# A change to a kernel

A Trainium2 kernel in Tile. Each change is traced through the code before it is run; then its result is given, and at the end why.

## The inputs

From the reference program:

~~~python
D_MODEL = 2048
BATCH = 1
SEQ = 256
DEPTH = 2
HEAD_DIM = 128
FOX_HEADS = D_MODEL // (2 * HEAD_DIM)
NSA_HEADS = D_MODEL // (2 * HEAD_DIM)
NSA_GROUP_SIZE = 4
NSA_KV_GROUPS = NSA_HEADS // NSA_GROUP_SIZE
FOX_W = FOX_HEADS * HEAD_DIM
NSA_W = NSA_HEADS * HEAD_DIM
NSA_KV_W = NSA_KV_GROUPS * HEAD_DIM
ROPE_DIM = HEAD_DIM // 4
ROPE_THETA = 500000.0
CMP_LEN = 32
CMP_STRIDE = 16
CMP_HIDDEN = 256
SLC_LEN = 64
SLC_TOP = 16
WINDOW = 512
FOX_Q_BLOCK = 128
NSA_Q_BLOCK = 64
FFN_HIDDEN = ((8 * D_MODEL + 3 * 256 - 1) // (3 * 256)) * 256
EPS = 1e-6
NEG_INF = -1e30
FORCE_SCORE = 1e6
IN_SIZES = [FOX_W, FOX_W, FOX_W, FOX_HEADS, NSA_W,
            NSA_KV_W, NSA_KV_W, NSA_KV_W, NSA_KV_W, NSA_KV_W, NSA_KV_W,
            NSA_HEADS * 3, D_MODEL, D_MODEL]
IN_W = sum(IN_SIZES)
kernel_name = "fox_nsa_parallel_hybrid"
_drawn_inputs = setup_inputs
def setup_inputs(seed: int = 0) -> dict:
    key = jax.random.key(seed)
    ks = jax.random.split(key, 24)
    f32 = jnp.float32
    def w(k, shape, fan_in):
        return jax.random.normal(k, shape, f32) * (fan_in ** -0.5)
    def gain(k):
        return 1.0 + 0.02 * jax.random.normal(k, (DEPTH, D_MODEL), f32)
    L = DEPTH
    return {
        "x": jax.random.normal(ks[0], (BATCH, SEQ, D_MODEL), f32),
        "norm_mix_pre": gain(ks[1]),
        "norm_mix_post": gain(ks[2]),
        "norm_ffn_pre": gain(ks[3]),
        "norm_ffn_post": gain(ks[4]),
        "w_in": w(ks[5], (L, D_MODEL, IN_W), D_MODEL),
        "fox_forget_bias": jax.random.uniform(ks[6], (L, FOX_HEADS), f32, 1.0, 4.0),
        "cmp_k_pe": 0.1 * jax.random.normal(ks[7], (L, CMP_LEN, HEAD_DIM), f32),
        "cmp_k_w1": w(ks[8], (L, CMP_LEN * HEAD_DIM, CMP_HIDDEN), CMP_LEN * HEAD_DIM),
        "cmp_k_w2": w(ks[9], (L, CMP_HIDDEN, HEAD_DIM), CMP_HIDDEN),
        "cmp_v_pe": 0.1 * jax.random.normal(ks[10], (L, CMP_LEN, HEAD_DIM), f32),
        "cmp_v_w1": w(ks[11], (L, CMP_LEN * HEAD_DIM, CMP_HIDDEN), CMP_LEN * HEAD_DIM),
        "cmp_v_w2": w(ks[12], (L, CMP_HIDDEN, HEAD_DIM), CMP_HIDDEN),
        "w_up_fox": w(ks[13], (L, FOX_W, D_MODEL), FOX_W),
        "w_up_nsa": w(ks[14], (L, NSA_W, D_MODEL), NSA_W),
        "w_out": w(ks[15], (L, D_MODEL, D_MODEL), D_MODEL),
        "w_ffn_gate": w(ks[16], (L, D_MODEL, FFN_HIDDEN), D_MODEL),
        "w_ffn_up": w(ks[17], (L, D_MODEL, FFN_HIDDEN), D_MODEL),
        "w_ffn_down": w(ks[18], (L, FFN_HIDDEN, D_MODEL), FFN_HIDDEN),
    }
def setup_inputs(seed=0):
    import zlib
    import numpy as np
    out = dict(_drawn_inputs(seed))
    spreads = {}
    factors = {'norm_ffn_post': 3.556, 'cmp_k_pe': 4.977}
    for name, (base, spread) in spreads.items():
        noise = np.random.default_rng([zlib.crc32(name.encode()), seed]).standard_normal(out[name].shape)
        drawn = base * np.exp(spread * noise) if base else spread * noise
        out[name] = __import__('jax').numpy.asarray(drawn.astype(out[name].dtype))
    for name, factor in factors.items():
        out[name] = (out[name] * factor).astype(out[name].dtype)
    return out
~~~

## The kernel

This version passes the check below. Parts that the changes do not touch are left out, as marked.

~~~python
import math
from collections import deque
from contextlib import ExitStack
import numpy as np
import concourse.bass as bass
import concourse.tile as tile
from concourse import mybir
from concourse._compat import with_exitstack
F32 = mybir.dt.float32
F32R = mybir.dt.float32r
BF16 = mybir.dt.bfloat16
I32 = mybir.dt.int32
AF = mybir.ActivationFunctionType
OP = mybir.AluOpType
AX = mybir.AxisListType
DEPTH, SEQ, DM = 2, 256, 2048
HD = 128
FH, NH, NG, HG = 8, 8, 2, 4
FOXW = FH * HD
FFN = 5632
IN_W = 9760
ROPE = 32
CL, CS, CHID = 32, 16, 256
NC = (SEQ - CL) // CS + 1
THETA = 500000.0
EPS = 1e-6
NEG = -1e30
SCALE = HD ** -0.5
C_FQ, C_FK, C_FV, C_FF = 0, 1024, 2048, 3072
C_NQ, C_NKC, C_NVC, C_NKS, C_NVS, C_NKW, C_NVW = 3080, 4104, 4360, 4616, 4872, 5128, 5384
C_NG, C_GF, C_GN = 5640, 5664, 7712
KT = DM // 128
FFN_PARTS = ((0, 6), (6, 11))
SEVEN = 2
SLOTS = 37
RAWS = 5
LAG = (3, 4)
KEPT = (1, 1)
ROOM_OUT = 10
ROOM_DOWN = 10
def host_consts():
    parts, at = [], {}
    pos = 0
    def put(name, a):
        nonlocal pos
        full = np.zeros((128, a.shape[1]), np.float32)
        full[: a.shape[0]] = a
        at[name] = (pos, a.shape[0], a.shape[1])
        parts.append(full)
        pos += a.shape[1]
    f = np.float32
# ... lines 52 to 56 left out
    def table(p):
        ang = p.astype(f)[:, None] * inv[None, :]
        c, s = np.cos(ang).astype(f), np.sin(ang).astype(f)
        return np.concatenate([c, c], 1), np.concatenate([-s, s], 1)
# ... lines 61 to 67 left out
    put("csin", s)
    cm = np.full((128, 2, 16), 2 * NEG, f)
    for t in range(2):
        cm[:, t, :NC] = np.where(end[None, :] <= (i + 128 * t)[:, None], 0.0, NEG)
# ... lines 72 to 81 left out
CONSTS, AT = host_consts()
@with_exitstack
def trunk(ctx: ExitStack, tc: tile.TileContext, I: dict, consts: bass.AP, out: bass.AP):
    nc = tc.nc
    cp = ctx.enter_context(tc.tile_pool(name="cp", bufs=1))
    sp = ctx.enter_context(tc.tile_pool(name="sp", bufs=2))
    rp = ctx.enter_context(tc.tile_pool(name="rp", bufs=RAWS))
    S = ctx.enter_context(tc.tile_pool(name="S", bufs=SLOTS))
    banks = [ctx.enter_context(tc.tile_pool(name=f"b{i}", bufs=1, space=bass.MemoryType.PSUM)) for i in range(8)]
    dp = ctx.enter_context(tc.tile_pool(name="dp", bufs=1, space=bass.MemoryType.DRAM))
    ctx.enter_context(tc.manual_schedule())
    act, dve, pool, pe = nc.scalar, nc.vector, nc.gpsimd, nc.tensor
    def slot(shape, dt, name):
        return S.tile(shape, dt, tag="s", name=name)
    stage = {}
    def open_stage(name):
        stage["guard"] = tc.tile_pool(name=name, bufs=2, side="right")
        stage["pool"] = stage["guard"].__enter__()
    def close_stage():
        stage.pop("guard").__exit__(None, None, None)
        del stage["pool"]
    def small(shape, dt, name, bufs=2):
        return sp.tile(shape, dt, tag=name, name=name, bufs=bufs)
    def staged(shape, dt, name, bufs=2):
        return stage["pool"].tile(shape, dt, tag=name, name=name, bufs=bufs)
    use = {"main": deque(range(4)), "side": deque(range(4, 8))}
    def bank(i, name):
        return banks[i].tile([128, 512], F32, tag="b", name=name)
    def next_bank(kind, name):
        i = use[kind].popleft()
        use[kind].append(i)
        return bank(i, name)
    def main_ps(name):
        return next_bank("main", name)
    def side_ps(name):
        return next_bank("side", name)
    def f32(ap):
        return ap.bitcast(F32)
    def copy(eng, o, i, scale=None):
        if eng is act:
            act.activation(o, i, AF.Copy, scale=1.0 if scale is None else scale)
        elif scale is None:
            dve.tensor_copy(o, i)
        else:
            dve.tensor_scalar(o, i, scale, None, op0=OP.mult)
    def split(hi, lo, src, scale=None):
        copy(act, hi, src, scale)
        if scale is None:
            dve.tensor_tensor(lo, src, f32(hi), op=OP.subtract)
        else:
            dve.scalar_tensor_tensor(lo, src, scale, f32(hi), op0=OP.mult, op1=OP.subtract)
    x_in = I["x"][0]
    def load_x(src, ts=(0, 1)):
        xs = [[None, None], [None, None]]
        for t in ts:
            for i in range(2):
                xs[t][i] = slot([128, 1024], F32, f"x{t}{i}")
                nc.sync.dma_start(xs[t][i], src[t * 128:(t + 1) * 128, i * 1024:(i + 1) * 1024])
        return xs
    gp = slot([128, 2, 128], F32, "gp")
    gst, pst = gp[:64, 0], gp[:, 1]
    ct = cp.tile([128, consts.shape[1]], F32, name="ct")
    warm = cp.tile([128, 2], F32, name="warm")
    minus_half = warm[:, 0:1]
    dve.memset(minus_half, -0.5)
    for k, nm in enumerate(("norm_mix_pre", "norm_ffn_pre")):
        nc.scalar.dma_start(gst[k * 32:(k + 1) * 32, :], I[nm].rearrange("l (k p) -> (l k) p", p=128))
    nc.sync.dma_start(ct[:, 0:128], consts[:, 0:128])
    copy(act, warm[:, 1:2], minus_half)
    x_first = load_x(x_in, (0,))
    def cst(name):
        o, r, n = AT[name]
        return ct[:r, o:o + n]
    ident, tri = cst("ident"), cst("tri")
    ones = tri[:, 127:128].to_broadcast([128, 128])
    fb = cp.tile([128, DEPTH, 8], F32, name="fb")
    identb = cp.tile([128, 128], BF16, name="identb")
    masks = cp.tile([128, 288], BF16, name="masks")
    rows = cst("rows")
    def late_gen():
        nc.scalar.dma_start(ct[:, 128:], consts[:, 128:])
        for k, nm in enumerate(("cmp_k_pe", "cmp_v_pe")):
            nc.scalar.dma_start(pst[k * 64:(k + 1) * 64, :], I[nm].rearrange("l p d -> (l p) d"))
        b = I["fox_forget_bias"]
        nc.scalar.dma_start(fb.rearrange("p l h -> p (l h)"),
                            bass.AP(tensor=b.tensor, offset=b.offset, ap=[[0, 128], [1, DEPTH * 8]]))
        for _ in range(6):
# ... lines 169 to 173 left out
        dve.tensor_copy(peT, tp[:, 0:128])
        yield
    gT = cp.tile([128, 64], F32, name="gT")
    peT = cp.tile([128, 128], F32, name="peT")
    junk = cp.tile([128, 512], BF16, name="junk")
    units = []
    def stream(w, k0, nk, c0, n, per=2):
        ids = []
        for k in range(k0, k0 + nk, per):
            ids.append(len(units))
            units.append({"src": (w, k, c0), "per": per, "n": n})
        return ids
    st = {"raw": 0, "split": 0, "done": 0, "seen": 0, "calls": 0}
    def emit_raw(i):
        u = units[i]
        (w, k, c0), per, n = u["src"], u["per"], u["n"]
        t = rp.tile([128, 1024], F32, tag="raw", name="raw")
        u["raw"] = t[:, :per * n].rearrange("p (k n) -> p k n", k=per)
        nc.sync.dma_start(u["raw"], w[k * 128:(k + per) * 128, c0:c0 + n].rearrange("(k p) n -> p k n", p=128))
    def split_sums(g, u):
        def parts(src):
            hi, lo = slot([128, 2, 512], F32R, "wh"), slot([128, 2, 512], F32R, "wl")
            copy(act, hi, src)
            return hi, lo
        def low(hi, lo, src):
            dve.tensor_tensor(lo, src, f32(hi), op=OP.subtract)
        rg, ru = g.pop("raw"), u.pop("raw")
        gh, gl = parts(rg)
        q = slot([128, 2, 512], F32R, "wq")
        copy(act, q[:, 0], ru[:, 1])
        low(gh, gl, rg)
        low(q[:, 0], q[:, 1], ru[:, 1])
        dve.tensor_tensor(ru[:, 1], ru[:, 1], ru[:, 0], op=OP.subtract)
        dve.tensor_tensor(ru[:, 0], ru[:, 0], rg[:, 0], op=OP.subtract)
        xh, xl = parts(ru)
        dve.tensor_tensor(rg[:, 0], ru[:, 1], rg[:, 0], op=OP.add)
        dve.tensor_tensor(rg[:, 1], rg[:, 1], rg[:, 0], op=OP.subtract)
        yh, yl = parts(rg)
        low(xh, xl, ru)
        low(yh, yl, rg)
        g["right"] = [(h[:, i], l[:, i]) for h, l, i in
                      ((gh, gl, 0), (gh, gl, 1), (q[:, 0:1], q[:, 1:2], 0), (yh, yl, 1),
                       (xh, xl, 0), (yh, yl, 0), (xh, xl, 1))]
    def emit_split(i):
        u = units[i]
        while st["raw"] < min(i + RAWS, len(units)):
            emit_raw(st["raw"])
            st["raw"] += 1
        if "block" in u:
            split_sums(u, units[u["block"]])
            return 2
        hi = slot([128, u["per"], u["n"]], F32R, "wh")
        lo = slot([128, u["per"], u["n"]], F32R, "wl")
        split(hi, lo, u.pop("raw"))
        u["hi"], u["lo"] = hi, lo
        return 1
    room = {"ahead": 4, "units": 8, "slow": False}
    def budget(units_alive, ahead=4):
        room["units"], room["ahead"] = units_alive, ahead
    def ensure(i):
        st["seen"] = max(st["seen"], i + 1)
        until = min(st["seen"] + room["ahead"], st["done"] + room["units"], st["split"] + (2 if st["split"] < 24 else 1))
        st["calls"] += 1
        if room["slow"] and st["calls"] % 2:
            until = 0
        while st["split"] < min(max(i + 1, until), len(units)):
            st["split"] += emit_split(st["split"])
    def finish(i):
        st["done"] = i + 1
        units[i]["hi"] = units[i]["lo"] = units[i]["right"] = None
    side = deque()
    waiting = deque()
    width = {"n": 2}
    def step(g):
        try:
            next(g)
            return True
        except StopIteration:
            return False
    def pump(n=1):
        for _ in range(n):
            while len(side) < width["n"] and waiting:
                side.append(waiting.popleft())
            if not side:
                return
            g = side.popleft()
            if step(g):
                side.append(g)
    def drain():
        while side or waiting:
            pump()
    class Once:
        def __init__(self, g):
            self.g, self.have, self.over = g, set(), False
        def __iter__(self):
            return self
        def __next__(self):
            try:
                self.have.add(next(self.g))
            except StopIteration:
                self.over = True
                raise
        def need(self, key):
            while key not in self.have and not self.over:
                step(self)
    def part(ids, ps, lhs, u, j, t, n, before=None):
        nk = units[u]["per"]
        last = len(ids) - 1
        for jj in range(nk):
            kt = j * nk + jj
            if before is not None:
                before(t, kt)
            ah, al = lhs(t, kt)
            hi, lo = units[u]["hi"][:, jj, :], units[u]["lo"][:, jj, :]
            first, end = j == 0 and jj == 0, j == last and jj == nk - 1
            pe.matmul(ps[t][:, :n], ah, hi, start=first, stop=False)
            pe.matmul(ps[t][:, :n], ah, lo, start=False, stop=False)
            pe.matmul(ps[t][:, :n], al, hi, start=False, stop=end)
    def chunk(ids, lhs, evac, before=None, skew=0, head=0, on_t0=None, beside=None,
              after=None):
        n = units[ids[0]]["n"]
        ps = [main_ps(f"acc{t}") for t in range(2)]
        groups, j = [], 0
        while j < len(ids):
            size = head if j == 0 and head else skew if skew and j == len(ids) - skew else 1
            groups.append(range(j, j + size))
            j += size
        for gi, g in enumerate(groups):
            for t in range(2):
                for j in g:
                    ensure(ids[j])
                    part(ids, ps, lhs, ids[j], j, t, n, before)
                    if t:
                        finish(ids[j])
                        if beside is not None:
                            step(beside)
                        if after is not None:
                            after(j)
                    pump()
                if gi == len(groups) - 1:
                    evac(t, ps[t][:, :n])
                    if t == 0 and on_t0 is not None:
                        on_t0()
    def product(ps, left, right, first, last):
        (ah, al), (bh, bl) = left, right
        pe.matmul(ps, ah, bh, start=first, stop=False)
        pe.matmul(ps, ah, bl, start=False, stop=False)
        pe.matmul(ps, al, bh, start=False, stop=last)
    def square_chunk(pairs, lhs, sums, between, evac):
        use["side"] = deque([7])
        ps = {i: bank(b, f"acc{i}") for i, b in ((1, 2), (5, 0), (6, 1), (7, 6), (2, 4), (4, 5), (3, 3))}
        for p, (g, u) in enumerate(pairs[:SEVEN]):
            k1, k2 = 2 * p, 2 * p + 1
            left = {1: lhs(0, k1), 2: lhs(0, k2), 4: lhs(1, k2)}
            left.update({f: sums(i, p) for i, f in enumerate((5, 6, 7, 3))})
            for n, f in enumerate((5, 6, 7, 2, 4, 1, 3)):
                if n % 2 == 0:
                    ensure(u)
                product(ps[f], left[f], units[g]["right"][f - 1], p == 0, p == SEVEN - 1 and f in (1, 5, 6, 7))
            finish(g)
            finish(u)
        between(ps)
        use["side"] = deque([7, 1, 6, 0])
        ps[8] = bank(2, "acc8")
        last = len(pairs) - 1
        for p in range(SEVEN, last + 1):
            for i, u in enumerate(pairs[p]):
                for t in range(2):
                    if p < last or units[u].get("hi") is None:
                        ensure(u)
                    f = ((2, 4), (3, 8))[i][t]
                    for jj in range(2):
                        b = units[u]["hi"][:, jj, :], units[u]["lo"][:, jj, :]
                        product(ps[f], lhs(t, 2 * p + jj), b, f == 8 and p == SEVEN and jj == 0, p == last and jj == 1)
                    if t:
                        finish(u)
                    pump()
                    if p == last:
                        evac(t, i, ps[f])
        use["side"], use["main"] = deque([7, 6, 4, 5]), deque(range(4))
    def transpose4(dst, srcs):
        for j, s in enumerate(srcs):
            pe.transpose(dst[:, j * 128:(j + 1) * 128], s, ident)
    def rstd_of(ss, name):
        a = small([128, 8], F32, "nw", 4)
        r = small([128, 2], F32, name, 4)
        tt, ts = pool.tensor_tensor, pool.tensor_scalar
        tt(a[:, 0:2], ss[:, 0:2], ss[:, 2:4], op=OP.add)
        tt(a[:, 2:3], a[:, 0:1], a[:, 1:2], op=OP.add)
        ts(a[:, 3:4], a[:, 2:3], 1.0 / DM, EPS, op0=OP.mult, op1=OP.add)
        tt(a[:, 4:5], a[:, 3:4], minus_half, op=OP.pow)
        tt(a[:, 5:6], a[:, 4:5], a[:, 4:5], op=OP.mult)
        tt(a[:, 6:7], a[:, 5:6], a[:, 3:4], op=OP.mult)
        ts(a[:, 7:8], a[:, 6:7], -0.5, 1.5, op0=OP.mult, op1=OP.add)
        tt(r[:, 0:1], a[:, 4:5], a[:, 7:8], op=OP.mult)
        ts(r[:, 1:2], r[:, 0:1], SCALE, None, op0=OP.mult)
        return r
    def rope(x, heads, cos, sin, rows=128):
        h = ROPE // 2
        ta = small([128, 8, ROPE], F32, "ropea", 1)
        tb = small([128, 8, ROPE], F32, "ropeb", 1)
        a, b = ta[:rows, :heads], tb[:rows, :heads]
        pool.tensor_tensor(a, x[:, :, 0:ROPE], cos[:, None, :].to_broadcast([rows, heads, ROPE]), op=OP.mult)
        pool.tensor_tensor(b[:, :, 0:h], x[:, :, h:ROPE],
                           sin[:, None, 0:h].to_broadcast([rows, heads, h]), op=OP.mult)
        pool.tensor_tensor(b[:, :, h:ROPE], x[:, :, 0:h],
                           sin[:, None, h:ROPE].to_broadcast([rows, heads, h]), op=OP.mult)
        pool.tensor_tensor(x[:, :, 0:ROPE], a, b, op=OP.add)
    def to_aT(aT, t, c, x, gcol):
        tp = side_ps("tp")
        transpose4(tp, [x[:, j * 128:(j + 1) * 128] for j in range(4)])
        a = slot([128, 4, 2, 128], F32R, "aT")
        g = [gT[:, gcol + 4 * c + j:gcol + 4 * c + j + 1] for j in range(4)]
        src = [tp[:, j * 128:(j + 1) * 128] for j in range(4)]
        for j in range(4):
            copy(act, a[:, j, 0, :], src[j], g[j])
        for j in range(4):
            dve.scalar_tensor_tensor(a[:, j, 1, :], src[j], g[j], f32(a[:, j, 0, :]), op0=OP.mult, op1=OP.subtract)
        aT[t][c] = a
    def start_gen(t, xs, aT, rs, gcol):
# ... lines 394 to 398 left out
        def rows(c):
            return xs[t][c // 2][:, (c % 2) * 512:(c % 2) * 512 + 512]
# ... lines 401 to 408 left out
    def turn_gen(t, yg, ssy, xs, aT, rs, gcol, keep, lag):
# ... lines 410 to 412 left out
        def half(v, c):
            return v[t][c // 2][:, (c % 2) * 512:(c % 2) * 512 + 512]
        def add(c):
            dve.scalar_tensor_tensor(half(xs, c), half(yg, c), ry[:, 0:1], half(xs, c), op0=OP.mult, op1=OP.add)
        add(0)
        add(1)
        for _ in range(lag[t]):
# ... lines 420 to 428 left out
        for _ in range(KEPT[t]):
# ... lines 430 to 432 left out
    def end_gen(t, yg, ssy, xs):
        ry = rstd_of(ssy, "ry")
        for c in range(4):
            v = slice((c % 2) * 512, (c % 2) * 512 + 512)
            x, y = xs[t][c // 2][:, v], yg[t][c // 2][:, v]
            dve.scalar_tensor_tensor(x, y, ry[:, 0:1], x, op0=OP.mult, op1=OP.add)
            nc.sync.dma_start(out[0, t * 128:(t + 1) * 128, c * 512:(c + 1) * 512], x)
        yield "end"
    def sum_evac(yg, ssy, gb, c, partial):
        v = slice((c % 2) * 512, (c % 2) * 512 + 512)
        def go(t, p):
            y = yg[t][c // 2][:, v]
            if partial:
                dve.tensor_tensor(y, p, y, op=OP.add)
                p = y
            act.activation(junk, p, AF.Square, accum_out=ssy[t][:, c:c + 1])
            dve.tensor_tensor(y, p, gb[c // 2][:, v], op=OP.mult)
        return go
    def gain_rows(v):
        gb = [slot([128, 1024], F32, f"gb{i}") for i in range(2)]
        for i in range(2):
            nc.sync.dma_start(gb[i], bass.AP(tensor=v.tensor, offset=v.offset + i * 1024,
                                             ap=[[0, 128], [1, 1024]]))
        return gb
    def softmax(dst, src, nm, sm):
        act.activation(dst, src, AF.Exp, bias=nm, accum_out=sm)
    def pv(o, v, p, first, last, cols):
        (vh, vl), (ph, pl) = v, p
        pe.matmul(o[:, cols], vh, ph, start=first, stop=False)
        pe.matmul(o[:, cols], vh, pl, start=False, stop=False)
        pe.matmul(o[:, cols], vl, ph, start=False, stop=last)
    def qk(o, q, k, more):
        (qh, ql), (kh, kl) = q, k
        pe.matmul(o, qh, kh, start=True, stop=False)
        pe.matmul(o, qh, kl, start=False, stop=False)
        pe.matmul(o, ql, kh, start=False, stop=not more)
    def store_o(oT, h, o):
        if h % 2 == 0:
            oT[h // 2] = slot([128, 2, 2, 256], F32R, "oT")
        t = oT[h // 2]
        split(t[:, h % 2, 0, :], t[:, h % 2, 1, :], o[:, :256])
    def fox_head(L, h):
# ... lines 475 to 495 left out
        P = slot([128, 384], F32, "P")
# ... lines 497 to 505 left out
        PT = slot([128, 2, 384], F32R, "PT")
# ... lines 507 to 516 left out
    def nsa_head(L, h):
# ... lines 518 to 541 left out
        P = slot([128, 800], F32, "nP")
# ... lines 543 to 545 left out
        for t, b, src, at, n in pieces:
# ... lines 547 to 552 left out
        for t, b, src, at, n in pieces:
# ... lines 554 to 562 left out
        PA = slot([128, 2, 512], F32R, "PA")
        split(PA[:, 0, :], PA[:, 1, :], ta)
        PB = slot([128, 2, 512], F32R, "PB")
        PC = PB[:, :, 256:512]
# ... lines 567 to 591 left out
        src = bass.AP(tensor=tp.tensor, offset=tp.offset,
                      ap=[list(tp.ap[0]), [1, CL], [256, NG], [CS, NC]])
# ... lines 594 to 632 left out
        act.activation(w, w, AF.Exp, scale=-2.0 * math.sqrt(2.0 / math.pi))
# ... lines 634 to 636 left out
        for _ in range(4):
# ... lines 638 to 679 left out
    def gates_gen(L, l):
# ... lines 681 to 698 left out
        for _ in range(4):
# ... lines 700 to 702 left out
        pe.matmul(pc[:104, 128:256], lf[:, 0], ones, start=True, stop=False)
        pe.matmul(pc[:104, 128:256], lf[:, 1], tri, start=False, stop=True)
        C = staged([128, 2, 256], F32R, "C", 1)
        hi = staged([128, 256], F32R, "Chi", 1)
        for k in range(2):
            copy(act, C[:, k, :], rows[:, 9 - k:10 - k].to_broadcast([128, 256]))
            b = 64 * k
            dve.tensor_copy(C[b:b + 8, k, :], pc[b:b + 8, 0:256])
            dve.tensor_copy(hi[b + 32:b + 40], pc[b + 32:b + 40, 0:256])
            dve.tensor_tensor(C[b + 32:b + 40, k, :], pc[b + 32:b + 40, 0:256], f32(hi[b + 32:b + 40]), op=OP.subtract)
        L["C"] = C
        yield
    def plan(l):
        w = I["w_in"][l]
        P = {}
        P["nsa"] = [(c, stream(w, 0, KT, C_FF + 432 * c, 432)) for c in (2, 3, 4, 5, 0, 1)]
        P["fox"] = []
        for i, c in enumerate((0, 1, 2, 3, 4, 5)):
            if i >= 2:
                P["fox"].append((c, stream(w, 0, KT, 512 * c, 512)))
                continue
            ids = [[], []]
            for k in range(8):
                ids[0] += stream(w, 2 * k, 2, 512 * c, 512)
                ids[1] += stream(I["cmp_v_w1" if i else "cmp_k_w1"][l], 4 * k, 4, 0, CHID, 4)
            P["fox"].append((c, ids[0]))
            P[f"cmp{i}"] = ids[1]
# ... lines 730 to 734 left out
        P["out"] = [stream(I["w_out"][l], 0, KT, 512 * c, 512) for c in range(4)]
        P["ffn"], P["down"] = [], []
        for c0, c1 in FFN_PARTS:
            for c in range(c0, c1):
                if c < 2:
                    a = stream(I["w_ffn_gate"][l], 0, KT, 512 * c, 512)
                    P["ffn"].append((a, stream(I["w_ffn_up"][l], 0, KT, 512 * c, 512)))
                    continue
                pairs = []
                for k in range(0, KT, 2):
                    pairs.append([stream(I[nm][l], k, 2, 512 * c, 512)[0] for nm in ("w_ffn_gate", "w_ffn_up")])
                    if k < 2 * SEVEN:
                        units[pairs[-1][0]]["block"] = pairs[-1][1]
                P["ffn"].append(pairs)
            P["down"].append([stream(I["w_ffn_down"][l], 4 * c0, 4 * (c1 - c0), 512 * c, 512) for c in range(4)])
        return P
    segs = [("ff", C_FF, 8), ("nq", C_NQ, 1024), ("kc", C_NKC, 512), ("ks", C_NKS, 256), ("vs", C_NVS, 256),
            ("kw", C_NKW, 256), ("vw", C_NVW, 256), ("ng", C_NG, 24)]
    def run_layer(l, P, aT, rs, turns, x_src, x_mid, x_next):
        def lhs_a(t, kt):
            a = aT[t][kt // 4]
            return a[:, kt % 4, 0, :], a[:, kt % 4, 1, :]
        def wait_a(t, kt):
            if turns[t] is not None:
                turns[t].need(kt // 4)
            if t and kt == 4:
                budget(8)
        open_stage(f"mix{l}")
        L = {"bl": {}, "ch": {}, "onsa": {}, "ofox": {}, "ps": {}}
        L["kT"] = [staged([128, 2, 528], F32R, "kT") for g in range(NG)]
        nq = L["nq"] = [slot([128, 1024], F32, f"nq{t}") for t in range(2)]
        L["kcvc"] = slot([128, 2, 512], F32, "kcvc")
        L["kskw"] = slot([128, 2, 512], F32, "kskw")
        nv = L["nv"] = [slot([128, 2, 512], F32R, f"nv{t}") for t in range(2)]
        sg = L["sg"] = staged([128, 2, 32], F32, "sg")
        def nsa_evac(c):
            lo, hi = C_FF + 432 * c, C_FF + 432 * (c + 1)
            def go(t, p):
                if turns[t] is not None:
                    turns[t].need("rs")
                eng = act if t == 0 else dve
                r = rs[t][:, 0:1]
                for nm, at, n in segs:
                    a, b = max(at, lo), min(at + n, hi)
                    if a >= b:
                        continue
                    src, o = p[:, a - lo:b - lo], slice(a - at, b - at)
                    if nm == "ff":
                        copy(eng, sg[:, t, 0:8][:, o], src, r)
                    elif nm == "ng":
                        copy(eng, sg[:, t, 8:32][:, o], src, r)
                    elif nm == "nq":
                        copy(eng, nq[t][:, o], src, rs[t][:, 1:2])
                    elif nm == "kc":
                        copy(eng, L["kcvc"][:, t, o], src, r)
                    elif nm in ("ks", "kw"):
                        k = 0 if nm == "ks" else 256
                        copy(eng, L["kskw"][:, t, k + o.start:k + o.stop], src, r)
                    else:
                        k = 0 if nm == "vs" else 256
                        o = slice(k + o.start, k + o.stop)
                        split(nv[t][:, 0, o], nv[t][:, 1, o], src, r)
            return go
        width["n"] = 2
        for i, (c, ids) in enumerate(P["nsa"]):
# ... lines 800 to 810 left out
            head = 0 if i else 8 if l else 4
            chunk(ids, lhs_a, nsa_evac(c), before=None if i else wait_a, head=head)
            if i == 1:
                L["w2"] = staged([128, 2, 2, 128], F32, "w2", 1)
# ... lines 815 to 829 left out
        def fox_evac(c):
            o = slice((c % 2) * 512, (c % 2) * 512 + 512)
            def go(t, p):
                eng = act if t == 0 else dve
                if c < 2:
                    copy(eng, fq[t][:, o], p, rs[t][:, 1:2])
                elif c < 4:
                    copy(eng, fk[t][:, o], p, rs[t][:, 0:1])
                else:
                    v = fv[t][c - 4] = slot([128, 2, 512], F32R, "fv")
                    split(v[:, 0, :], v[:, 1, :], p, rs[t][:, 0:1])
            return go
# ... lines 842 to 853 left out
        def lhs_o(oT):
            def go(t, kt):
                o = oT[kt // 2][:, kt % 2]
                return o[:, 0, t * 128:(t + 1) * 128], o[:, 1, t * 128:(t + 1) * 128]
            return go
        def mix_gen(t, c):
            m = mix[t][c // 2][:, (c % 2) * 512:(c % 2) * 512 + 512]
            tp = side_ps("mT")
            transpose4(tp, [m[:, j * 128:(j + 1) * 128] for j in range(4)])
            a = slot([128, 4, 2, 128], F32R, "mixT")
            split(a[:, :, 0, :], a[:, :, 1, :], tp.rearrange("p (k t) -> p k t", k=4))
            mixT[t][c] = a
            yield "made"
        for nm in ("n", "f"):
            if nm == "f":
                budget(8)
            for c in range(4):
                ga, ua = P[nm][c]
                sgc = [None, None]
                def gate_evac(t, p):
                    sgc[t] = staged([128, 512], F32, "sgc")
                    act.activation(sgc[t], p, AF.Sigmoid, scale=rs[t][:, 0:1])
                def up_evac(t, p):
                    m = mix[t][c // 2][:, (c % 2) * 512:(c % 2) * 512 + 512]
                    if nm == "n":
                        dve.tensor_tensor(m, p, sgc[t], op=OP.mult)
                    else:
                        dve.tensor_tensor(sgc[t], p, sgc[t], op=OP.mult)
                        dve.tensor_tensor(m, m, sgc[t], op=OP.add)
                chunk(ga, lhs_a, gate_evac)
                if c == 0:
                    drain()
                    if nm == "n":
                        for h in range(FH):
                            waiting.append(fox_head(L, h))
                chunk(ua, lhs_o(L["onsa"] if nm == "n" else L["ofox"]), up_evac)
                if nm == "f":
                    made = [Once(mix_gen(t, c)) for t in range(2)]
# ... lines 892 to 895 left out
        def lhs_m(t, kt):
            a = mixT[t][kt // 4]
            return a[:, kt % 4, 0, :], a[:, kt % 4, 1, :]
        def wait_m(t, kt):
            if kt == 12:
                made[t].need("made")
        def y_rows():
            return [[slot([128, 1024], F32, f"yg{t}{i}") for i in range(2)] for t in range(2)]
        def tail(ids4, lhs, gb, xs, yg, partial, wait, gen):
            ssy = [small([128, 4], F32, "ssy", 4) for t in range(2)]
            turns = [None, None]
            def turn(t):
                turns[t] = Once(gen(t, yg, ssy[t], xs))
                waiting.append(turns[t])
                step(turns[t])
                room["slow"] = t == 0
            for c in range(4):
                end = c == 3
                if c == 2:
                    budget(room["units"], 11)
                chunk(ids4[c], lhs, sum_evac(yg, ssy, gb, c, partial), skew=8 if end else 0,
                      before=None if c else wait, on_t0=(lambda: turn(0)) if end else None)
                if c == 0:
                    drain()
            turn(1)
            return turns
        budget(ROOM_OUT)
        aT2, rs2 = [[None] * 4, [None] * 4], [None, None]
        g2 = (2 + l) * 16
        turns2 = tail(P["out"], lhs_m, gb, xs, y_rows(), False, wait_m,
                      lambda t, yg, ss, xs: turn_gen(t, yg, ss, xs, aT2, rs2, g2, x_mid, LAG))
        del xs, gb
        def lhs_a2(t, kt):
            a = aT2[t][kt // 4]
            return a[:, kt % 4, 0, :], a[:, kt % 4, 1, :]
        def wait_a2(t, kt):
            turns2[t].need(kt // 4)
        hT = [[None] * 11, [None] * 11]
        made = [None, None]
        open_stage(f"ffn{l}")
        late = []
        def h_gen(t, c, hb):
            tp = side_ps("hT")
            transpose4(tp, [hb[:, t, j * 128:(j + 1) * 128] for j in range(4)])
            a = slot([128, 4, 2, 128], F32R, "hT")
            split(a[:, :, 0, :], a[:, :, 1, :], tp.rearrange("p (k t) -> p k t", k=4))
            hT[t][c] = a
            yield "made"
        def made_of(c, hb):
            for t in range(2):
                made[t] = Once(h_gen(t, c, hb))
                late.append(made[t])
        def hand_on():
            waiting.extend(late)
            late.clear()
        rest = [None, None]
        sums = {}
        p2 = [None, None]
        def powers(t):
            p2[t], rest[t] = staged([128, 1], F32, "p2"), staged([128, 1], F32, "rest")
            r = rs2[t][:, 0:1].bitcast(I32)
            dve.tensor_scalar(p2[t].bitcast(I32), r, 0x7F800000, None, op0=OP.bitwise_and)
            dve.tensor_scalar(rest[t].bitcast(I32), r, 0x007FFFFF, 0x3F800000, op0=OP.bitwise_and, op1=OP.bitwise_or)
        def spread():
            for _ in range(6):
                yield
            tp = side_ps("rb")
            for t in range(2):
                pe.transpose(tp[:, t * 128:(t + 1) * 128], p2[t].to_broadcast([128, 128]), ident)
            sums["rb"] = staged([128, 2, 128], F32, "rb", 1)
            dve.tensor_copy(sums["rb"], tp[:, 0:256].rearrange("p (t n) -> p t n", t=2))
            yield "rb"
        def alike(have, j):
            if j < 4 or j % 2:
                return
            have.need("rb")
            rb = sums["rb"]
            for c, t in [(c, t) for c in range(j // 2 - 1 if j > 4 else 0, j // 2) for t in range(2)]:
                a = aT2[t][c].rearrange("p k s n -> p (k s) n")
                dve.tensor_tensor(a, f32(a), rb[:, t:t + 1, :].to_broadcast([128, 8, 128]), op=OP.mult)
        def left_sums():
            n = 2 * SEVEN
            full = slot([128, 2, n, 128], F32, "full")
            for t in range(2):
                a = aT2[t][0]
                dve.tensor_tensor(full[:, t], f32(a[:, :n, 0, :]), f32(a[:, :n, 1, :]), op=OP.add)
            v = full.rearrange("p t (q k) n -> p t q k n", k=2)
            a11, a12, a21, a22 = v[:, 0, :, 0], v[:, 0, :, 1], v[:, 1, :, 0], v[:, 1, :, 1]
            sm = slot([128, 4, SEVEN, 128], F32, "sm")
            dve.tensor_tensor(sm[:, 0], a21, a22, op=OP.add)
            dve.tensor_tensor(sm[:, 1], sm[:, 0], a11, op=OP.subtract)
            dve.tensor_tensor(sm[:, 2], a11, a21, op=OP.subtract)
            dve.tensor_tensor(sm[:, 3], a12, sm[:, 1], op=OP.subtract)
            hi = staged([128, 4, SEVEN, 128], F32R, "smh", 1)
            lo = staged([128, 4, SEVEN, 128], F32R, "sml", 1)
            split(hi, lo, sm)
            sums["hi"], sums["lo"] = hi, lo
        def lhs_s(i, p):
            return sums["hi"][:, i, p, :], sums["lo"][:, i, p, :]
        def ffn(c):
            hb = staged([128, 2, 512], F32, "hb")
            if c < 2:
                ga, ua = P["ffn"][c]
                scale = rest if c else rs2
                def gate_evac(t, p):
                    if c == 0:
                        turns2[t].need("rs")
                        powers(t)
                    act.activation(hb[:, t], p, AF.Silu, scale=scale[t][:, 0:1])
                def up_evac(t, p):
                    dve.scalar_tensor_tensor(hb[:, t], p, scale[t][:, 0:1], hb[:, t], op0=OP.mult, op1=OP.mult)
                if c:
                    chunk(ga, lhs_a2, gate_evac)
                    left_sums()
                    chunk(ua, lhs_a2, up_evac)
                else:
                    chunk(ga, lhs_a2, gate_evac, before=wait_a2, head=8)
                    drain()
                    budget(8, 8)
                    have = Once(spread())
                    waiting.append(have)
                    chunk(ua, lhs_a2, up_evac, after=lambda j: alike(have, j))
                    alike(have, 8)
                made_of(c, hb)
                if c == 0:
                    hand_on()
                return
            hu = staged([128, 2, 512], F32, "hu", 1)
            def between(ps):
                copy(act, hb[:, 0], ps[1])
                dve.tensor_tensor(hu[:, 1], ps[6], hb[:, 0], op=OP.add)
                dve.tensor_tensor(hb[:, 1], ps[7], hu[:, 1], op=OP.add)
                dve.tensor_tensor(hu[:, 0], ps[5], hu[:, 1], op=OP.add)
                dve.tensor_tensor(hu[:, 1], ps[5], hb[:, 1], op=OP.add)
                hand_on()
            def evac(t, right, p):
                o = (hu if right else hb)[:, t]
                dve.tensor_tensor(o, p, o, op=OP.add)
                if right:
                    dve.scalar_tensor_tensor(hb[:, t], o, rest[t][:, 0:1], hb[:, t], op0=OP.mult, op1=OP.mult)
                else:
                    act.activation(o, o, AF.Silu, scale=rest[t][:, 0:1])
            square_chunk(P["ffn"][c], lhs_a2, lhs_s, between, evac)
            made_of(c, hb)
        def lhs_h(c0):
            def go(t, kt):
                a = hT[t][c0 + kt // 4]
                return a[:, kt % 4, 0, :], a[:, kt % 4, 1, :]
            return go
        def wait_h(c0, c1):
            def go(t, kt):
                if kt == 4 * (c1 - c0 - 1):
                    made[t].need("made")
            return go
        (a0, a1), (b0, b1) = FFN_PARTS
        for c in range(a0, a1):
            ffn(c)
        hand_on()
        yg = y_rows()
        for c in range(4):
            def keep_evac(t, p):
                copy(dve if t else act, yg[t][c // 2][:, (c % 2) * 512:(c % 2) * 512 + 512], p)
            chunk(P["down"][0][c], lhs_h(a0), keep_evac, before=None if c else wait_h(a0, a1))
        drain()
        for c in range(b0, b1):
            ffn(c)
        hand_on()
        xs = load_x(x_mid)
        gb = gain_rows(I["norm_ffn_post"][l])
        budget(ROOM_DOWN)
        if l + 1 < DEPTH:
            aT3, rs3 = [[None] * 4, [None] * 4], [None, None]
            g3 = (l + 1) * 16
            turns3 = tail(P["down"][1], lhs_h(b0), gb, xs, yg, True, wait_h(b0, b1),
                          lambda t, yg, ss, xs: turn_gen(t, yg, ss, xs, aT3, rs3, g3, x_next, LAG))
            close_stage()
            return aT3, rs3, turns3
        tail(P["down"][1], lhs_h(b0), gb, xs, yg, True, wait_h(b0, b1), end_gen)
        drain()
        close_stage()
# ... lines 1076 to 1084 left out
    x_keep = [dp.tile([SEQ, DM], F32, name=f"xk{i}") for i in range(3)]
    src = x_in
    for l in range(DEPTH):
        aT, rs, turns = run_layer(l, plans[l], aT, rs, turns, src, x_keep[2 * l], x_keep[1] if l == 0 else None)
        src = x_keep[1]
_INS = ["x", "norm_mix_pre", "norm_mix_post", "norm_ffn_pre", "norm_ffn_post", "w_in", "fox_forget_bias",
        "cmp_k_pe", "cmp_k_w1", "cmp_k_w2", "cmp_v_pe", "cmp_v_w1", "cmp_v_w2",
        "w_up_fox", "w_up_nsa", "w_out", "w_ffn_gate", "w_ffn_up", "w_ffn_down"]
def kernel(**inputs):
# ... lines 1094 to 1097 left out
    for name in _INS:
        a = np.ascontiguousarray(inputs[name])
        arrays[f"in_{name}"] = a
        aps[name] = nc.dram_tensor(f"in_{name}", a.shape, mybir.dt.from_np(a.dtype), kind="ExternalInput").ap()
    arrays["consts"] = CONSTS
    consts = nc.dram_tensor("consts", CONSTS.shape, F32, kind="ExternalInput").ap()
    out = nc.dram_tensor("out", (1, SEQ, DM), F32, kind="ExternalOutput").ap()
# ... lines 1105 to 1109 left out
~~~

## The check

Each version is built for the chip and then run in the instruction-level simulator with its race detector on. The run must end, and the outputs must be finite and agree with the reference within bounds. A version can fail by a data race, a semaphore race, a deadlock, NaN or inf, wrong values, a read of memory that it has not written, or a refusal by the build. The simulator fills memory that was never written with NaN and refuses most reads of bytes that still belong to an earlier tile. Tile gives a tile its slot at its first write; tiles of one tag take their slots in the order in which the code first writes them, while other ready work may be reordered; a deadlock over slots is found when the kernel is built.

## Change 1, to the kernel above

~~~diff
--- before.py
+++ after.py
@@ -31,7 +31,7 @@
 C_NG, C_GF, C_GN = 5640, 5664, 7712
 KT = DM // 128
 FFN_PARTS = ((0, 6), (6, 11))
-SEVEN = 2
+SEVEN = 3
 SLOTS = 37
 RAWS = 5
 LAG = (3, 4)
@@ -319,38 +319,44 @@
         pe.matmul(ps, ah, bh, start=first, stop=False)
         pe.matmul(ps, ah, bl, start=False, stop=False)
         pe.matmul(ps, al, bh, start=False, stop=last)
-    def square_chunk(pairs, lhs, sums, between, evac):
-        use["side"] = deque([7])
-        ps = {i: bank(b, f"acc{i}") for i, b in ((1, 2), (5, 0), (6, 1), (7, 6), (2, 4), (4, 5), (3, 3))}
-        for p, (g, u) in enumerate(pairs[:SEVEN]):
+    def square_chunk(pairs, lhs, sums, first_read, between, evac):
+        use["side"] = deque([6, 7])
+        ps = {i: bank(b, f"acc{i}") for i, b in ((1, 0), (6, 4), (7, 5), (5, 3), (3, 2), (4, 1))}
+        sevens = pairs[:SEVEN]
+        for p, (g, u) in enumerate(sevens):
+            ensure(u)
             k1, k2 = 2 * p, 2 * p + 1
-            left = {1: lhs(0, k1), 2: lhs(0, k2), 4: lhs(1, k2)}
-            left.update({f: sums(i, p) for i, f in enumerate((5, 6, 7, 3))})
-            for n, f in enumerate((5, 6, 7, 2, 4, 1, 3)):
-                if n % 2 == 0:
-                    ensure(u)
-                product(ps[f], left[f], units[g]["right"][f - 1], p == 0, p == SEVEN - 1 and f in (1, 5, 6, 7))
+            right = units[g]["right"]
+            for f in (1, 6, 7, 5, 3, 4):
+                left = lhs(0, k1) if f == 1 else lhs(1, k2) if f == 4 else sums(f, p)
+                product(ps[f], left, right[f - 1], p == 0, p == SEVEN - 1 and f in (1, 5, 6, 7))
+                if f == 1 and p == SEVEN - 1:
+                    first_read(ps[1])
+            units[g]["right"] = {1: right[1]}
+            ensure(u)
+        between(ps)
+        for p, (g, u) in enumerate(sevens):
+            product(ps[1], lhs(0, 2 * p + 1), units[g]["right"][1], False, False)
             finish(g)
             finish(u)
-        between(ps)
-        use["side"] = deque([7, 1, 6, 0])
-        ps[8] = bank(2, "acc8")
+            ensure(u)
+        use["side"] = deque([6, 7, 4, 5])
         last = len(pairs) - 1
         for p in range(SEVEN, last + 1):
             for i, u in enumerate(pairs[p]):
                 for t in range(2):
                     if p < last or units[u].get("hi") is None:
                         ensure(u)
-                    f = ((2, 4), (3, 8))[i][t]
+                    f = ((1, 4), (3, 5))[i][t]
                     for jj in range(2):
                         b = units[u]["hi"][:, jj, :], units[u]["lo"][:, jj, :]
-                        product(ps[f], lhs(t, 2 * p + jj), b, f == 8 and p == SEVEN and jj == 0, p == last and jj == 1)
+                        product(ps[f], lhs(t, 2 * p + jj), b, False, p == last and jj == 1)
                     if t:
                         finish(u)
                     pump()
                     if p == last:
                         evac(t, i, ps[f])
-        use["side"], use["main"] = deque([7, 6, 4, 5]), deque(range(4))
+        use["side"] = deque(range(4, 8))
     def transpose4(dst, srcs):
         for j, s in enumerate(srcs):
             pe.transpose(dst[:, j * 128:(j + 1) * 128], s, ident)
@@ -974,23 +980,24 @@
                 a = aT2[t][c].rearrange("p k s n -> p (k s) n")
                 dve.tensor_tensor(a, f32(a), rb[:, t:t + 1, :].to_broadcast([128, 8, 128]), op=OP.mult)
         def left_sums():
-            n = 2 * SEVEN
-            full = slot([128, 2, n, 128], F32, "full")
-            for t in range(2):
-                a = aT2[t][0]
-                dve.tensor_tensor(full[:, t], f32(a[:, :n, 0, :]), f32(a[:, :n, 1, :]), op=OP.add)
-            v = full.rearrange("p t (q k) n -> p t q k n", k=2)
-            a11, a12, a21, a22 = v[:, 0, :, 0], v[:, 0, :, 1], v[:, 1, :, 0], v[:, 1, :, 1]
-            sm = slot([128, 4, SEVEN, 128], F32, "sm")
-            dve.tensor_tensor(sm[:, 0], a21, a22, op=OP.add)
-            dve.tensor_tensor(sm[:, 1], sm[:, 0], a11, op=OP.subtract)
-            dve.tensor_tensor(sm[:, 2], a11, a21, op=OP.subtract)
-            dve.tensor_tensor(sm[:, 3], a12, sm[:, 1], op=OP.subtract)
-            hi = staged([128, 4, SEVEN, 128], F32R, "smh", 1)
-            lo = staged([128, 4, SEVEN, 128], F32R, "sml", 1)
-            split(hi, lo, sm)
-            sums["hi"], sums["lo"] = hi, lo
-        def lhs_s(i, p):
+            sums["hi"] = staged([128, 4, SEVEN, 128], F32R, "smh", 1)
+            sums["lo"] = staged([128, 4, SEVEN, 128], F32R, "sml", 1)
+            for p0 in range(0, SEVEN, 2):
+                n = min(2, SEVEN - p0)
+                full = slot([128, 2, n, 2, 128], F32, "full")
+                for t in range(2):
+                    a = aT2[t][p0 // 2]
+                    dve.tensor_tensor(full[:, t].rearrange("p q k n -> p (q k) n"), f32(a[:, :2 * n, 0, :]),
+                                      f32(a[:, :2 * n, 1, :]), op=OP.add)
+                a11, a12, a21, a22 = full[:, 0, :, 0], full[:, 0, :, 1], full[:, 1, :, 0], full[:, 1, :, 1]
+                sm = slot([128, 4, n, 128], F32, "sm")
+                dve.tensor_tensor(sm[:, 0], a21, a22, op=OP.add)
+                dve.tensor_tensor(sm[:, 1], sm[:, 0], a11, op=OP.subtract)
+                dve.tensor_tensor(sm[:, 2], a11, a21, op=OP.subtract)
+                dve.tensor_tensor(sm[:, 3], a12, sm[:, 1], op=OP.subtract)
+                split(sums["hi"][:, :, p0:p0 + n, :], sums["lo"][:, :, p0:p0 + n, :], sm)
+        def lhs_s(f, p):
+            i = (5, 6, 7, 3).index(f)
             return sums["hi"][:, i, p, :], sums["lo"][:, i, p, :]
         def ffn(c):
             hb = staged([128, 2, 512], F32, "hb")
@@ -1021,21 +1028,23 @@
                     hand_on()
                 return
             hu = staged([128, 2, 512], F32, "hu", 1)
+            def first_read(p):
+                copy(act, hb[:, 0], p)
             def between(ps):
-                copy(act, hb[:, 0], ps[1])
-                dve.tensor_tensor(hu[:, 1], ps[6], hb[:, 0], op=OP.add)
-                dve.tensor_tensor(hb[:, 1], ps[7], hu[:, 1], op=OP.add)
-                dve.tensor_tensor(hu[:, 0], ps[5], hu[:, 1], op=OP.add)
-                dve.tensor_tensor(hu[:, 1], ps[5], hb[:, 1], op=OP.add)
+                dve.tensor_tensor(hb[:, 1], ps[6], hb[:, 0], op=OP.add)
+                dve.tensor_tensor(hu[:, 0], ps[5], hb[:, 1], op=OP.add)
+                dve.tensor_tensor(hu[:, 1], ps[7], hb[:, 1], op=OP.add)
                 hand_on()
             def evac(t, right, p):
-                o = (hu if right else hb)[:, t]
-                dve.tensor_tensor(o, p, o, op=OP.add)
-                if right:
-                    dve.scalar_tensor_tensor(hb[:, t], o, rest[t][:, 0:1], hb[:, t], op0=OP.mult, op1=OP.mult)
-                else:
-                    act.activation(o, o, AF.Silu, scale=rest[t][:, 0:1])
-            square_chunk(P["ffn"][c], lhs_a2, lhs_s, between, evac)
+                if not right:
+                    if t:
+                        dve.tensor_tensor(hb[:, 1], p, hu[:, 1], op=OP.add)
+                        p = hb[:, 1]
+                    act.activation(hb[:, t], p, AF.Silu, scale=rest[t][:, 0:1])
+                    return
+                dve.tensor_tensor(hu[:, t], p, hu[:, t], op=OP.add)
+                dve.scalar_tensor_tensor(hb[:, t], hu[:, t], rest[t][:, 0:1], hb[:, t], op0=OP.mult, op1=OP.mult)
+            square_chunk(P["ffn"][c], lhs_a2, lhs_s, first_read, between, evac)
             made_of(c, hb)
         def lhs_h(c0):
             def go(t, kt):
~~~

### Trace

1. Hunks in order.
 - `SEVEN` goes from 2 to 3. This sets the number of block pairs per chunk in `plan` and the shapes of `smh`/`sml`.
 - `square_chunk` moves the accumulators to banks 0 (f=1), 4 (6), 5 (7), 3 (5), 2 (3) and 1 (4). f=2 is added later onto `ps[1]`, the eighth bank tile goes, and side banks become 6, 7, then 6, 7, 4, 5. `finish` moves to a second loop and the `ensure` calls move.
 - `left_sums` builds its sums in groups of up to 2 pairs, using slots `full` and `sm`. `lhs_s` is indexed by f.
 - `first_read`, `between` and `evac` rewrite the use of `hb` and `hu`.

2. Is the algebra intact? From `split_sums`, the right factors are 1=B11, 2=B21, 3=B22, 4=B21-T2, 5=B12-B11, 6=T2=B22-B12+B11 and 7=B22-B12. The left sums are S1=A21+A22 (5), S2=S1-A11 (6), S3=A11-A21 (7) and S4=A12-S2 (3). `first_read` saves M1. `between` then gives hb1=M1+M6, hu0=that+M5 and hu1=that+M7. `ps[1]` becomes M1+M2, which is C11. `ps[4]`+hu1 is C21, `ps[3]`+hu0 is C12 and `ps[5]`+hu1 is M5+U3, which is C22. The values are right.

3. Do the accumulators survive their reads? M1 starts with `p == 0`, and later products pass `first=False`. The Trainium skill's PSUM page says that stop changes nothing, that reads leave the written bits alone, and that a synchronised mid-group read is allowed. Each of the six groups has its own bank, so no start clears another's bits. `between` gives each VectorE instruction one PSUM input. Closed.

4. `left_sums` at SEVEN=3: for p0=0, n=2, `full` is 2*2*2*128*4 = 4096 bytes and `sm` is 4*2*128*4 = 4096 bytes. For p0=2, n=1, `aT2[t][1][:, :2]` is read and both tiles are half that size. `alike` scaled these aT tiles earlier, and the last `alike(have, 8)` closes that. `smh`/`sml` are written at p 0:2 and 2:3, so every index is covered.

5. How far ahead do the splits run? A normal unit takes two 4096-byte slots. A block pair takes seven: gh, gl, q, xh, xl, yh, yl. `budget(8, 8)` holds, and `ensure` limits the target to min(seen+8, done+8, split+1). Number a chunk's units 0..15, with the next chunk at 16. In the first loop done=0, so split reaches 8. The second loop sets done to 2, 4, 6 and split to 9, 10, 11. At units 6 and 7 split goes to 15, and at 8 it reaches 16.
 - u=9, done=9: the target is 17, so pair 16/17 is emitted and split=18.
 - u=11, done=11: the target is 19, so pair 18/19 is emitted and split=20.
 - u=13, done=13: the target is 21, so unit 20 is emitted. Under SEVEN=3 it carries "block", so pair 20/21 takes seven slots and split=22.
 This happens at u=13, t=0, which precedes every `evac` of the chunk, since those belong to p==last (units 14, 15).

6. How many slots are held there? Take c=9 going to c=10. `aT2` holds 8, because c=10 still reads it. `yg` holds 4, because `keep_evac` filled it and the tail reads it. `hT` for c=6, 7, 8 holds 6, because c=8 was handed on in c=9's `between`. The base is 18. Three block pairs add 21, giving 39 against `SLOTS = 37`. Units 13, 14, 15 hold 6 more until the PE is done with them. With SEVEN=2 the same point has 18+14+2 = 34 once those units are gone, which fits.

7. Is a shortage only a delay? The units 13..15 can be released: their matmuls use splits already emitted and banks already owned. Afterwards 32 slots are held and 5 are free for pair 20/21. First writes come in the order gh and q (ACT), gl (DVE), xh, yh (ACT), then `low(xh, xl, ru)` and `low(yh, yl, rg)` on DVE. The last two, xl and yl, have no slot. The DVE queue stops at xl.

8. Who can release another slot? Not `hT`, `yg` or `aT2`, whose readers come later. The next candidates are the q, x and y tiles of pair 16/17, read in c=10's first loop. The order there is f = 1, 6, 7, 5, 3, 4. After 1, 6 and 7 none is released: x is read again by f=5, y by f=4, q by f=3. gh and gl are kept for f=1 and the second loop.

9. Can the PE reach f=5? Bank 3 still holds c=9's `acc5`. Its last read is `dve.tensor_tensor(hu[:, t], p, hu[:, t], op=OP.add)` in `evac(1, 1, ps[5])`, written after the u=13 `ensure`, so it stands on DVE behind xl. `manual_schedule` is in force, and one queue keeps that order. The cycle: xl waits for a slot of pair 16/17, that waits for PE products from f=5 on, f=5 waits for bank 3, and bank 3 waits for a DVE read behind xl.

10. Could an earlier boundary be hit first? For c=8 to 9 the base is 8+4+4 = 16, and 16+21 = 37 fits exactly. For c=4 to 5 it is 8+8 = 16, again 37. So c=9 to 10 is the first to overflow.

11. Could the local name `right` matter? It keeps the whole list of a pair referenced past `units[g]["right"] = {1: right[1]}`. If release follows Python references, this holds more slots, never fewer. The finding in step 9 does not rest on it.

12. `hb`/`hu`: in `evac`, left t=1 reads hu1 before right t=1 overwrites it, both on DVE through tracked tiles. `hu` and `hb` keep their shapes. `smh` and `sml` each grow from 4096 to 6144 bytes, 4 KiB together; no total can be formed from the printed lines.

13. Weighing: algebra, banks and operands close. The slot cycle comes from fixed counts, 39 needed against 37, with the needed PSUM read queued behind the blocked write. The omitted parts of `plan` and `turn_gen` do not supply slots at this point. The forecast is a deadlock over the "s" slots, found when the kernel is built.

Verdict before the run: it deadlocks (chance of passing: 14 in 100).

### Result

The version deadlocked.

~~~text
DeadlockException: Deadlock detected!
Tile raw_10574 (needed by I-10575, InstDMACopy from kernel.py::192) is waiting for a slot of tag 'raw' (without tag= or offset=, a tile's tag is its name) of pool 'rp' (bufs=5); all of that tag's slots are held by raw_10408, raw_10453, raw_10455, raw_10500, raw_10502.
Tile wl_10514 (needed by I-10521, InstTensorTensor from kernel.py::199) is waiting for a slot of tag 's' of pool 'S' (bufs=37); all of that tag's slots are held by aT_6017, aT_6045, aT_6066, aT_6093, aT_6222, aT_6244, aT_6270, aT_6297, hT_10016, hT_10343, hT_10363, hT_9649, hT_9669, hT_9996, wh_10410, wh_10419, wh_10424, wh_10457, wh_10466, wh_10471, wh_10504, wh_10513, wh_10518, wl_10411, wl_10420, wl_10425, wl_10458, wl_10467, wl_10472, wl_10505, wq_10413, wq_10460, wq_10507, yg00_8257, yg01_8258, yg10_8259, yg11_8260.
Tile acc5_10571 (needed by I-10591, InstMatmult from kernel.py::319) is waiting for a slot of tag 'b' of pool 'b3' (bufs=1); all of that tag's slots are held by acc5_10224.
If the tiles on a line above must be live at the same time, raise bufs= for their tag or give some of them another tag.
  line 1114, in kernel: with tile.TileContext(nc) as tc:
~~~

## Trying a fix

Steps 5 to 9 found this fault. `wl_10514` is xl of the third block pair: 8 aT, 6 hT, 4 yg, 14 slots of two pairs and 5 of the third hold all 37. `acc5_10571` waits for `acc5_10224` in b3. A repair must keep the third split behind the last `evac`.

~~~diff
--- before.py
+++ after.py
@@ -346,5 +346,5 @@
             for i, u in enumerate(pairs[p]):
                 for t in range(2):
-                    if p < last or units[u].get("hi") is None:
+                    if p < last - 1 or units[u].get("hi") is None:
                         ensure(u)
                     f = ((1, 4), (3, 5))[i][t]
~~~

At unit 13 split stays 20, so 32 slots are held. Pair 20/21 is split at the next chunk's first `ensure`, after every `evac`. Its xl and yl still wait, but the bank reads now precede them, and the PE can finish pair 16/17 and free five slots; pair 18/19 frees five more for units 22 and 23. Remaining risks are the 4 KiB growth of `smh` and `sml`, and continuing `ps[1]` and `ps[5]` after stop, none yet simulated. Chance of passing: 77 in 100.

The patched version stopped with an error in the simulator.

~~~text
RuntimeError: I-6986: start=False matmul into acc1_6916 outside an open accumulation group in that PSUM bank (none started, already stopped, or the data belongs to another group): missing start=True?
~~~

### A second try, on top of the first

The slot deadlock is gone: the patched version was built and reached the simulator. It had hidden a fault that step 3 passed over. `acc1_6916` is `ps[1]`. Its f=1 products at p == SEVEN - 1 end with stop set, and the second loop then adds f=2 with `False` as first, so the bank's group is already stopped. The change's `product(ps[1], ..., False, False)` set this off. `ps[5]` has the same slip: stopped in the first loop, then continued at p == SEVEN. A repair can open a new group in each bank once its product has been read, and add the products read so far outside PSUM. Dropping stop would instead leave both reads inside an open group, which no run has shown the simulator to accept. M1 must then enter C11 from hb0, and M5 must enter C22 from hu1.

~~~diff
--- before.py
+++ after.py
@@ -337,5 +337,5 @@
         between(ps)
         for p, (g, u) in enumerate(sevens):
-            product(ps[1], lhs(0, 2 * p + 1), units[g]["right"][1], False, False)
+            product(ps[1], lhs(0, 2 * p + 1), units[g]["right"][1], p == 0, False)
             finish(g)
             finish(u)
@@ -351,5 +351,5 @@
                     for jj in range(2):
                         b = units[u]["hi"][:, jj, :], units[u]["lo"][:, jj, :]
-                        product(ps[f], lhs(t, 2 * p + jj), b, False, p == last and jj == 1)
+                        product(ps[f], lhs(t, 2 * p + jj), b, f == 5 and p == SEVEN and jj == 0, p == last and jj == 1)
                     if t:
                         finish(u)
@@ -1032,14 +1032,13 @@
                 copy(act, hb[:, 0], p)
             def between(ps):
-                dve.tensor_tensor(hb[:, 1], ps[6], hb[:, 0], op=OP.add)
-                dve.tensor_tensor(hu[:, 0], ps[5], hb[:, 1], op=OP.add)
-                dve.tensor_tensor(hu[:, 1], ps[7], hb[:, 1], op=OP.add)
+                dve.tensor_tensor(hu[:, 1], ps[6], hb[:, 0], op=OP.add)
+                dve.tensor_tensor(hb[:, 1], ps[7], hu[:, 1], op=OP.add)
+                dve.tensor_tensor(hu[:, 0], ps[5], hu[:, 1], op=OP.add)
+                dve.tensor_tensor(hu[:, 1], ps[5], hb[:, 1], op=OP.add)
                 hand_on()
             def evac(t, right, p):
                 if not right:
-                    if t:
-                        dve.tensor_tensor(hb[:, 1], p, hu[:, 1], op=OP.add)
-                        p = hb[:, 1]
-                    act.activation(hb[:, t], p, AF.Silu, scale=rest[t][:, 0:1])
+                    dve.tensor_tensor(hb[:, t], p, hb[:, t], op=OP.add)
+                    act.activation(hb[:, t], hb[:, t], AF.Silu, scale=rest[t][:, 0:1])
                     return
                 dve.tensor_tensor(hu[:, t], p, hu[:, t], op=OP.add)
~~~

Each stopped bank now starts afresh after its reads: bank 0 with f=2 at p == 0, bank 3 at p == SEVEN. The saved parts are hb0=M1, hb1=M1+M6+M7, hu0=M1+M6+M5 and hu1=hb1+M5, and each `evac` adds its bank to one of them. Groups 3 and 4 stay open until the last pair. No tile or slot is added. The rounding of three pairs and any fault behind this one stay open, but the counts favour a pass. Chance of passing: 86 in 100.

The patched version passed the check.

The first patched version was built, so the slot guard alone removes the deadlock; the pass shows that the restarted groups, on top of it, meet the rest of the check. Neither was run on a chip. The patch cures both for the check, giving up reads ahead at units 12 and 13 and the continued `ps[1]` and `ps[5]` sums. `ensure` still counts units. "A repair must keep the third split": an earlier bank 3 read would also break the cycle. "Each stopped bank": only banks 0 and 3 restart; f=6 and f=7 do not.

## Why change 1 failed

The rule comes from the code: `ensure` limits by units, while a block pair takes seven slots for two units. `SEVEN = 2` protected these lines with 34 slots there and with acc5's last read in `between`. The second rule is the simulator's: in this kernel a product with `start=False` needs an open group. The Trainium skill's PSUM page gives stop no effect on trn2, so there only the checker objects. Before, no stopped group was continued.

On a chip. The build stops while the instructions are being ordered, so no program exists and nothing reaches a chip.

The trace in hindsight. Steps 5 to 9 decided the deadlock. Recounted, 39, 34 and the boundary from chunk 9 to 10 hold.

Step 3 is right about the chip's written bits, but "Closed" did not allow for the simulator's rule on stopped groups, so step 13's "banks" did not close for the check either.

Step 4 is false in "the last `alike(have, 8)` closes that": that call scales c=3 only, while `aT2[t][0]` and `aT2[t][1]` are scaled by the call at j=4, still before `left_sums`.

Step 10 leaves one boundary uncounted, though its conclusion holds. The last chunk of `P["down"][0]` starts with 8 `aT2`, 12 `hT` and 4 `yg`, and reaches the third pair of chunk 6 at its unit 9. The `hT` tiles have their last reads in this chunk, in matmuls that do not need the blocked write. Once they and the chunk's own units are freed, 12 slots plus 21 are needed, 33 in all.

Step 11 is conditional. The pass supports the factors of step 2, with its sums regrouped by the patch, and shows that the 4 KiB of step 12 fit. The stopped groups were the second fault, and no step named them.

To carry over. When a change raises how many look-ahead units are expensive ones, recount the held slots at the farthest prefetch in the fullest iteration. Then check whether the blocked write stands ahead, on its engine, of the accumulator read that the next reader's bank needs. When an accumulator is read and used again, check its start and stop flags against the checker's rule as well as the chip's.
